# A change to a kernel

A Trainium2 kernel in raw Bass. Each change is traced through the code before it is run; then its result is given, and at the end why.

## The inputs

From the reference program:

~~~python
D_MODEL = 1024
BATCH = 1
SEQ = 512
DEPTH = 2
HEAD_DIM = 64
EPS = 1e-6
N_BRANCH = 3
CONV_WIDTH = D_MODEL
CONV_KERNEL = 31
RET_HEADS = 4
RET_QK_DIM = D_MODEL // RET_HEADS
RET_V_DIM = 2 * RET_QK_DIM
RET_CHUNK = 128
RET_THETA = 10000.0
ATTN_HEADS = D_MODEL // HEAD_DIM
ATTN_KV_HEADS = 4
ATTN_WINDOW = 128
ATTN_BLOCK = 128
ROPE_THETA = 500000.0
ROPE_DIM = HEAD_DIM // 4
IN_SPLITS = (
    2 * CONV_WIDTH,
    CONV_WIDTH,
    RET_HEADS * RET_QK_DIM,
    RET_HEADS * RET_QK_DIM,
    RET_HEADS * RET_V_DIM,
    RET_HEADS * RET_V_DIM,
    ATTN_HEADS * HEAD_DIM,
    ATTN_KV_HEADS * HEAD_DIM,
    ATTN_KV_HEADS * HEAD_DIM,
    ATTN_HEADS * HEAD_DIM,
    N_BRANCH * D_MODEL,
)
IN_WIDTH = sum(IN_SPLITS)
DEPTH_2 = 1
CHUNK = 64
GM_BLOCK = 128
GM_GROUP_DIM = 128
GM_WIDTH = D_MODEL
GM_GROUPS = GM_WIDTH // GM_GROUP_DIM
HG_DK = 128
HG_DV = 128
HG_HEADS = D_MODEL // 128
HG_KWIDTH = HG_HEADS * HG_DK
HG_WIDTH = HG_HEADS * HG_DV
HG_CHUNK = 16
def setup_inputs(seed=0):
    out = dict(first_inputs(seed))
    for name, value in second_inputs(seed + 1).items():
        if name != "x":
            out[name + "_2"] = value
    return out
def setup_inputs(seed=0):
    import zlib
    import numpy as np
    out = dict(_drawn_inputs(seed))
    spreads = {}
    factors = {'conv_b': 3.066,
     'conv_ln_g': 5.144,
     'conv_ln_b': 5.909,
     'q_norm_g': 8.0,
     'k_norm_g': 8.0,
     'attn_sink': 8.0}
    for name, (base, spread) in spreads.items():
        noise = np.random.default_rng([zlib.crc32(name.encode()), seed]).standard_normal(out[name].shape)
        drawn = base * np.exp(spread * noise) if base else spread * noise
        out[name] = __import__('jax').numpy.asarray(drawn.astype(out[name].dtype))
    for name, factor in factors.items():
        out[name] = (out[name] * factor).astype(out[name].dtype)
    return out
~~~

## The kernel

This version passes the check below. Parts that the changes do not touch are left out, as marked.

~~~python
import concourse.bass as bass
from concourse import mybir
from contextlib import ExitStack
P = 128
T = 512
PRIMED = 1
D = 1024
NT = D // P
DEPTH = 2
TAPS = 31
PAD = TAPS // 2
CUTS = (14, 18, 22, 26, TAPS)
# ... lines 13 to 21 left out
LAYER_GROUPS = 39
LAYER_USES = 43
GLU, QKV0, RET, RET3, ATT, ATT_OUT, CONV_GATE, CONV_OUT, RET_GATE, W_OUT = (
# ... lines 25 to 29 left out
C_NORM, C_CB, C_CG, C_CLB = 0, 8, 16, 24
C_DW = 32
C_BG = C_DW + 8 * TAPS
C_QG, C_KG = C_BG + 24, C_BG + 25
C_SINK = C_BG + 26
C_RD = C_SINK + 16
NVEC = C_RD + 8
B_LN0, B_IN, B_GM, B_LB, B_OG, B_LN1, B_LN2, B_PLE = 0, 16, 80, 96, 112, 120, 136, 152
NVEC2 = 160
U_SIZE = 14208
U_A, U_B, U_C, U_VT, U_SG, U_T, U_VF, U_DT = 0, 2048, 4096, 6144, 8192, 10240, 12288, 13312
def build(nc, ins, out, xsave):
    f32, f32r, i16, i32 = mybir.dt.float32, mybir.dt.float32r, mybir.dt.int16, mybir.dt.int32
    A = mybir.ActivationFunctionType
    O = mybir.AluOpType
    AX = mybir.AxisListType.X
    ctx = ExitStack()
    with ctx:
        def sb(name, shape, dt=f32):
            return ctx.enter_context(nc.sbuf_tensor(name, shape, dt))
        raw = sb("raw", [P, 2, NT * P])
        whi = sb("whi", [P, 4, NT * P], f32r)
        wlo = sb("wlo", [P, 4, NT * P], f32r)
        hhi = sb("hhi", [P, NT, T], f32r)
        hlo = sb("hlo", [P, NT, T], f32r)
        zhi = sb("zhi", [P, NT, T], f32r)
        zlo = sb("zlo", [P, NT, T], f32r)
        cv = sb("cv", [P, NT, VW])
        yr = sb("yr", [P, NT, T])
        tab = sb("tab", [P, 2, T])
        amask = sb("amask", [P, 3 * P])
        ident = sb("ident", [P, P])
        ones = sb("ones", [P, P])
        blk64 = sb("blk64", [P, P])
        rot = sb("rot", [P, P])
        vec = sb("vec", [P, NVEC])
        vec2 = sb("vec2", [P, NVEC2])
        dist = sb("dist", [P, 896], i16)
        sm = sb("sm", [P, 112])
        lbs = sb("lbs", [P, 40])
        U = sb("U", [P, U_SIZE])
        gem = ctx.enter_context(nc.psum_tensor("gem", [P, 4, T], f32))
# ... lines 72 to 93 stand in the diff
        KT, VTK = tiles(11 * T, 4, P), tiles(12 * T, 4, P)
        KES, QDS = (dict(zip(SEGMENTS, [first] + [U[:, n * T:(n + 1) * T] for n in rest]))
                    for first, rest in ((KE, (14, 16, 18)), (QD, (15, 17, 19))))
        SS = tiles(20 * T, 3, P)
        at, DEC, KF, QF = 21 * T, {}, {}, {}
        for w in SEGMENTS:
            DEC[w], KF[w], QF[w] = (U[:, a:a + T // w] for a in range(at, at + 3 * T // w, T // w))
            at += 3 * T // w
        OH, OSQ, HT = (U[:, n * T:(n + 1) * T] for n in (22, 23, 24))
        VG = XC = tiles(0, 8)
        MG2 = PL = tiles(U_C, 8)
        SGB = tiles(U_SG, 4)
        GW = U[:, U_SG + 1024:U_SG + 2048].rearrange("p (a b) -> p a b", a=NT)
# ... lines 107 to 115 stand in the diff
        raw_in = [sem(f"raw_in{i}") for i in range(2)]
        hi_done, lo_done, slab_done = sem("hi_done"), sem("lo_done"), sem("slab_done")
        evac = [sem(f"evac{b}") for b in range(4)]
        const_in, x_in, x_out, tab_in, vec_in = (sem(n) for n in ("const_in", "x_in", "x_out", "tab_in", "vec_in"))
        gm_in, gb_in, p_in, out_done = (sem(n) for n in ("gm_in", "gb_in", "p_in", "out_done"))
        consts, passed = sem("consts"), sem("passed")
        sq_ready, sq_used, rstd = sem("sq_ready"), sem("sq_used"), sem("rstd")
        ln_mean, ln_cent, pre_ready = sem("ln_mean"), sem("ln_cent"), sem("pre_ready")
        h_ready, z_ready = sem("h_ready"), sem("z_ready")
        layer_done, out_ready = sem("layer_done"), sem("out_ready")
        lg_ready, dt_arg, dt_ready, roped = sem("lg_ready"), sem("dt_arg"), sem("dt_ready"), sem("roped")
        vt_done, vt_ready, score_done, st_ready = (sem(n) for n in ("vt_done", "vt_ready", "score_done", "st_ready"))
        pv_done, o_ready = sem("pv_done"), sem("o_ready")
        osum, omean, ocent, osq, ossq, ovar, orstd = (sem(n) for n in (
# ... lines 130 to 137 stand in the diff
        lb_arg, lb_exp, lb_ready = (sem(n) for n in ("lb_arg", "lb_exp", "lb_ready"))
        f_ready, lf_ready, scan_done, gap_ready, eb_ready, gap_exp, ke_ready, qd_ready = (sem(n) for n in (
            "f_ready", "lf_ready", "scan_done", "gap_ready", "eb_ready", "gap_exp", "ke_ready", "qd_ready"))
        klev_ready, lev_ready = sem("klev_ready"), sem("lev_ready")
        hg_t, hg_tr, hg_sc, hg_sel, hg_p, hg_up, hg_inter = (sem(n) for n in (
            "hg_t", "hg_tr", "hg_sc", "hg_sel", "hg_p", "hg_up", "hg_inter"))
        hg_osq, hg_var, hg_rstd = sem("hg_osq"), sem("hg_var"), sem("hg_rstd")
        vn_ready, vn_t, vnt_ready, gm_done, gm_read = (sem(n) for n in (
            "vn_ready", "vn_t", "vnt_ready", "gm_done", "gm_read"))
        sg_used = sem("sg_used")
        block = ctx.enter_context(nc.Block())
        def apart(eng):
            eng.sem_inc(passed, 1)
        @block.sync
        def _(sp):
            W = ins["slabs"]
            for s in range(2):
                sp.dma_start(raw[:, s, :], W[s]).then_inc(raw_in[s], 16)
            with sp.Fori(1, N_SLABS // 2) as g:
                for s in range(2):
                    sp.wait_ge(lo_done, g * 2 + (s - 1))
                    sp.dma_start(raw[:, s, :], W[g * 2 + s]).then_inc(raw_in[s], 16)
# ... lines 160 to 165 left out
        def _(pool):
            pool.memset(ones[:, :], 1.0).then_inc(consts, 1)
            pool.memset(EPS, RMS_EPS).then_inc(consts, 1)
            pool.memset(EPS5, LN_EPS).then_inc(consts, 1)
            pool.memset(ONE, 1.0).then_inc(consts, 1)
            pool.memset(cv[:, :, 0:PAD], 0.0).then_inc(consts, 1)
# ... lines 172 to 179 stand in the diff
            for k in range(N_SLABS % 4):
                low(N_SLABS // 4, k)
        @block.tensor
        def _(pe):
            pe.sem_inc(slab_done, 1)
            pe.sem_inc(sq_used, 1)
            pe.wait_ge(consts, 1)
            pe.wait_ge(const_in, 16 * 6)
            def gemm(G, k, outs, first=None):
                pe.wait_ge(lo_done, G * 4 + (k + 1))
                for bank, uses, terms in outs:
                    pe.wait_ge(evac[bank], uses + PRIMED)
                    for n, (r, hi, lo) in enumerate(terms):
                        if first is not None:
                            pe.wait_ge(first[0], first[1] + (n + 1))
                        wh = whi[:, k % 4, r * P:(r + 1) * P]
                        wl = wlo[:, k % 4, r * P:(r + 1) * P]
# ... lines 197 to 199 left out
                        mm = pe.matmul(o, wl, hi, start=False, stop=(n == len(terms) - 1))
                mm.then_inc(slab_done, 1)
            def full(G, k, uses, hi, lo, n=NT, first=None, k0=0):
                gemm(G, k, [(k % 4, uses + (k - k0) // 4, [(r, hi[:, r, :], lo[:, r, :]) for r in range(n)])], first)
            def hslab(G, k, uses, first=None, k0=0):
                full(G, k, uses, hhi, hlo, first=first, k0=k0)
            def zslab(G, k, uses, first=None, n=NT, k0=0):
                full(G, k, uses, zhi, zlo, n, first, k0)
            def abreast(G, ks, uses, first, k0=0):
                for k in ks:
                    pe.wait_ge(lo_done, G * 4 + (k + 1))
                    pe.wait_ge(evac[k % 4], uses + (k - k0) // 4 + PRIMED)
                for r in range(NT):
                    pe.wait_ge(h_ready, first + (r + 1))
                    for k in ks:
                        wh, wl = (w[:, k % 4, r * P:(r + 1) * P] for w in (whi, wlo))
# ... lines 216 to 218 left out
                        mm = pe.matmul(o, wl, hhi[:, r, :], start=False, stop=(r == NT - 1))
                        if r == NT - 1:
                            mm.then_inc(slab_done, 1)
# ... lines 222 to 224 left out
            def layer(L):
                g0, u0 = L * LAYER_GROUPS, L * LAYER_USES
# ... lines 227 to 245 left out
                def turn(hd, v):
                    pe.wait_ge(vt_ready, L * 18 + hd * 4 + max(v - 1, 0) + PRIMED)
                    for tb in range(4):
                        mm = pe.transpose(xp[:, 2 + v % 2, tb * P:(tb + 1) * P],
                                          VF[:, v % 2, tb * P:(tb + 1) * P], ident[:, :])
                    mm.then_inc(vt_done, 1)
                def scores(hd, j):
# ... lines 253 to 258 left out
                    for r in range(2):
                        mm = pe.matmul(xp[:, 2 + j % 2, :], QK[:, 2 + r, j * P:(j + 1) * P], QK[:, r, :],
                                       start=(r == 0), stop=(r == 1))
                    mm.then_inc(score_done, 1)
                def pv(hd, v):
                    if v == 0:
                        pe.wait_ge(st_ready, L * 16 + hd * 4 + 4)
                    for j in range(4):
                        mm = pe.matmul(xp[:, v, :], VT[:, j, v * P:(v + 1) * P], ST[:, j, :],
# ... lines 268 to 312 left out
                hslab(G + 1, 0, u + 1)
                mean(3)
                hslab(G + 1, 1, u + 1)
                hslab(G + 1, 2, u + 1)
                var(3)
                hslab(G + 1, 3, u + 1)
                for v in range(2):
                    pe.wait_ge(evac[2 + v], u + 2 + PRIMED)
                    for tb in range(4):
                        mm = pe.transpose(xp[:, 2 + v, tb * P:(tb + 1) * P],
                                          VF[:, v, tb * P:(tb + 1) * P], ident[:, :])
                    mm.then_inc(vt_done, 1)
# ... lines 325 to 405 stand in the diff
                with pe.Fori(2, 4) as it:
                    branch_out(G + it, u + it)
                pe.wait_ge(cssq, L + 1)
                pe.matmul(xp[:, 1, :], ones[:, :], TT[:, 0, :], start=True, stop=True).then_inc(cvar, 1)
                with pe.Fori(0, 2) as it:
                    for k in range(4):
                        hslab(g0 + (it + CONV_GATE[0]), k, u0 + (it + CONV_GATE[1]))
                with pe.Fori(0, 4) as it:
                    branch_out(g0 + (it + CONV_OUT[0]), u0 + (it + CONV_OUT[1]), (z_ready, L * 40 + 24 + PRIMED))
                with pe.Fori(0, 2) as it:
                    for k in range(4):
                        hslab(g0 + (it + RET_GATE[0]), k, u0 + (it + RET_GATE[1]))
# ... lines 418 to 422 left out
            def ln_stats(n, src, ready):
                for i in range(NT):
                    ready(i)
                    mm = pe.matmul(xp[:, 0, :], ones[:, :], src(i), start=(i == 0), stop=(i == NT - 1))
                mm.then_inc(ln_mean, 1)
# ... lines 428 to 438 left out
            def head_products(p, G, u):
                def rows(a, b):
                    for n in range(a, b):
                        k, r = n // NT, n % NT
                        if r == 0:
                            pe.wait_ge(lo_done, G * 4 + (k + 1))
                            pe.wait_ge(evac[k], u + PRIMED)
                        wh, wl = (w[:, k, r * P:(r + 1) * P] for w in (whi, wlo))
                        pe.matmul(gem[:, k, :], wh, hhi[:, r, :], start=(r == 0), stop=False)
                        pe.matmul(gem[:, k, :], wh, hlo[:, r, :], start=False, stop=False)
                        mm = pe.matmul(gem[:, k, :], wl, hhi[:, r, :], start=False, stop=(r == NT - 1))
                        if r == NT - 1:
                            mm.then_inc(slab_done, 1)
                def score(bank, keys, queries):
                    for tb in range(4):
                        c = slice(tb * P, (tb + 1) * P)
                        mm = pe.matmul(xp[:, bank, c], keys[:, c], queries[:, c], start=True, stop=True)
# ... lines 456 to 458 left out
                for n, src in enumerate((KES[P], VFH)):
                    for tb in range(4):
                        mm = pe.transpose(xp[:, n, tb * P:(tb + 1) * P], src[:, tb * P:(tb + 1) * P], ident[:, :])
# ... lines 462 to 498 left out
            def branch_out(G, u, first=None):
                hslab(G, 0, u)
                zslab(G, 1, u, first)
                hslab(G, 2, u)
                zslab(G, 3, u)
# ... lines 504 to 556 left out
        def _(act):
# ... lines 558 to 570 left out
            def tick(G, k):
                high(G, k + 3)
                act.wait_ge(slab_done, G * 4 + (k + 1) + PRIMED)
            def read(k, dst, func, bias=0.0, scale=1.0, bank=None):
                b = k % 4 if bank is None else bank
                act.activation(dst, gem[:, b, :], func, bias=bias, scale=scale).then_inc(evac[b], 1)
            def log_exp():
                act.preload_act_table_set("natural_log_exp_and_others")
# ... lines 579 to 585 left out
            def layer(L):
# ... lines 587 to 666 left out
                act.dma_start(tab[:, :, :], ins["tab_att"]).then_inc(tab_in, 16)
# ... lines 668 to 674 left out
                inv_sqrt(RS, xp[:, 1, :], T, EPS, orstd)
                tick(G + 1, 3)
                read(3, VF[:, 1, :], A.Copy)
                for v in range(2):
                    act.wait_ge(vt_done, L * 18 + 16 + v + 1)
                    act.activation(VTA[:, :, v * P:(v + 1) * P],
                                   xp[:, 2 + v, :].rearrange("p (a b) -> p a b", a=4), A.Copy)\
                        .then_inc(vt_ready, 1)
                for k in range(4):
                    high(G + 2, k + 3)
                def a_inv(n):
# ... lines 686 to 736 stand in the diff
                    with act.Fori(0, 4) as it:
                        G, u = g0 + (it + ph[0]), u0 + (it + ph[1])
                        for k in range(4):
                            tick(G, k)
                            if k % 2 == 0:
                                act.wait_ge(evac[k + 1], u + PRIMED)
                                read(k, SG[:, k // 2, :], A.Sigmoid, bias=vec[:, bass.ds(it * 2 + (base + k // 2), 1)])
                def merged(use):
                    act.wait_ge(evac[1], u0 + use + PRIMED)
                    act.wait_ge(evac[3], u0 + use + PRIMED)
                act.preload_act_table(A.Sigmoid)
# ... lines 748 to 753 left out
                with act.Fori(0, 2) as it:
                    for k in range(4):
                        tick(g0 + (it + CONV_GATE[0]), k)
                        i = it * 4 + k
                        act.wait_ge(z_ready, L * 40 + 24 + it * 4 + PRIMED)
                        read(k, SG[:, k, :], A.Silu)
                        act.wait_ge(cn, L * 8 + i + 1)
                        act.activation(TT[:, 2 + k % 2, :], TT[:, k % 2, :], A.Silu,
                                       bias=vec[:, bass.ds(i + C_CLB, 1)], scale=vec[:, bass.ds(i + C_CG, 1)])\
                            .then_inc(cs, 1)
                act.preload_act_table(A.Sigmoid)
                act.wait_ge(z_ready, L * 40 + 32 + PRIMED)
                gate_ticks(CONV_OUT, C_BG)
                merged(RET_GATE[1])
                with act.Fori(0, 2) as it:
                    for k in range(4):
                        tick(g0 + (it + RET_GATE[0]), k)
                        act.wait_ge(z_ready, L * 40 + 32 + it * 4 + PRIMED)
# ... lines 772 to 779 left out
            act.dma_start(tab[:, :, :], ins["tab_hg"]).then_inc(tab_in, 16)
# ... lines 781 to 933 left out
        def _(dve):
# ... lines 935 to 942 left out
            def split(hi, lo, src, count):
                dve.tensor_copy(hi, src)
                dve.drain()
                tt(lo, src, hi.bitcast(f32), O.subtract).then_inc(count, 1)
            def layer(L):
# ... lines 948 to 1030 left out
                def add_out(G, u, i=None):
                    for k in range(4):
                        product(G, k)
                        for j in range(2):
                            b, o = (2 * k + j) % 4, 2 * k + j
                            tt(yr[:, o, :], gem[:, b, :], yr[:, o, :], O.add).then_inc(evac[b], 1)
# ... lines 1037 to 1066 left out
                G, u = g0 + RET3[0], u0 + RET3[1]
                decay_arg(3)
                mask_scores(3)
                dve.drain()
                conv(6)
                sum4(OT, o_ready, L * 16 + 16, osum)
                center(3)
                dve.drain()
# ... lines 1075 to 1157 stand in the diff
                    tt(acc, get(0), get(1), O.add)
                    for i in range(2, NT):
                        dve.drain()
                        last = tt(acc, acc, get(i), O.add)
                    return last
                G, u = g0 + ATT_OUT[0], u0 + ATT_OUT[1]
# ... lines 1164 to 1177 left out
                for i in range(1, NT):
                    tt(TT[:, 1 + i % 2, :], y[i], y[i], O.mult)
                    dve.drain()
                    last = tt(TT[:, 0, :], TT[:, 0, :], TT[:, 1 + i % 2, :], O.add)
                last.then_inc(cssq, 1)
# ... lines 1183 to 1186 left out
                with dve.Fori(0, 2) as it:
                    for k in range(4):
                        i = it * 4 + k
                        tt(TT[:, k % 2, :], cv[:, i, PAD:PAD + T], RS, O.mult).then_inc(cn, 1)
                        product(g0 + (it + CONV_GATE[0]), k)
                        dve.wait_ge(evac[k], u0 + (it + CONV_GATE[1] + 1) + PRIMED)
# ... lines 1193 to 1197 left out
                with dve.Fori(0, 4) as it:
                    for k in (1, 3):
                        i = it * 2 + k // 2
                        product(g0 + (it + CONV_OUT[0]), k)
                        dve.wait_ge(evac[k - 1], u0 + (it + CONV_OUT[1] + 1) + PRIMED)
# ... lines 1203 to 1415 left out
            for n in FF_GROUPS:
# ... lines 1417 to 1427 left out
                with dve.Fori(0, 2) as it:
                    for k in range(2, 6):
                        product(Gp + (it + (2 + m0 // 4)), k)
                        y = cv[:, it * 4 + (k - 2), 0:T]
                        tt(y, gem[:, k % 4, :], y, O.add).then_inc(evac[k % 4], 1)
# ... lines 1433 to 1440 left out
def kernel(**inputs):
# ... lines 1442 to 1447 left out
    def put(tiles):
        slabs.append(tiles.reshape(tiles.shape[0], P, NT * P))
    heads = [8 * p + 4 * h + m for p in range(2) for m in range(4) for h in range(2)]
    perm = np.concatenate([np.arange(64 * h, 64 * h + 64) for h in heads])
    for l in range(DEPTH):
# ... lines 1453 to 1456 left out
        aq = _matmul_layout(a["w_in"][l][:, o:o + D][:, perm])
        ak, av = w[80:82], w[82:84]
        ag = _matmul_layout(a["w_in"][l][:, 84 * P:92 * P][:, perm])
# ... lines 1460 to 1463 left out
        def qkv(h):
            put(rq[2 * h:2 * h + 2])
            put(rk[2 * h:2 * h + 2])
            put(rv[4 * h:4 * h + 4])
        wr = a["w_ret_out"][l].reshape(HEADS, 4, P, 4, 2, P)
        def ret_out(h):
            put(wr[h].transpose(2, 1, 3, 0, 4))
        qkv(0)
        for h in range(HEADS):
            put(rg[4 * h:4 * h + 4])
            if h < HEADS - 1:
                qkv(h + 1)
            else:
# ... lines 1477 to 1485 stand in the diff
            put(gl[16 + i:17 + i])
            put(wa[i:i + 1])
        put(conv_gate)
        for i in range(NT):
            put(gl[i:i + 1])
            put(wc[i:i + 1])
        put(gl[8:16])
        put(_matmul_layout(a["w_out"][l]))
# ... lines 1494 to 1513 left out
    for n in FF_GROUPS:
# ... lines 1515 to 1517 left out
        part = np.zeros((NT, P, NT, P), f)
# ... lines 1519 to 1543 left out
    rot = np.zeros((P, P), f)
# ... lines 1545 to 1550 left out
    part, col = np.arange(P)[:, None], np.arange(P)[None, :]
    bad = f(-1e30)
    amask = np.zeros((P, 3 * P), f)
# ... lines 1554 to 1580 left out
~~~

## The check

Each version is built for the chip and then run in the instruction-level simulator with its race detector on. The run must end, and the outputs must be finite and agree with the reference within bounds. A version can fail by a data race, a semaphore race, a deadlock, NaN or inf, wrong values, a read of memory that it has not written, or a refusal by the build. The simulator fills memory that was never written with NaN and refuses most reads of bytes that still belong to an earlier tile.

## Change 1, to the kernel above

~~~diff
--- before.py
+++ after.py
@@ -72,22 +72,34 @@
         xp = ctx.enter_context(nc.psum_tensor("xp", [P, 4, T], f32))
         def tiles(off, n, w=T):
             return U[:, off:off + n * w].rearrange("p (a b) -> p a b", a=n)
-        def sbank(b):
-            return (xp[:, 0, :], xp[:, 1, :], gem[:, 0, :])[b % 3]
-        def tbank(b):
-            return (xp[:, 2, :], gem[:, 1, :])[b % 2]
+        def width(n):
+            return 3 * P if n in (1, 2) else 2 * P
+        def scores_of(s, n):
+            first, second = (0, 1) if s < 8 else (2, 3)
+            if n in (0, 3):
+                c = (n // 3) * 2 * P
+                return gem[:, first, c:c + 2 * P]
+            return gem[:, second, 0:3 * P] if n == 1 else xp[:, 2, 0:3 * P]
+        def turned_of(n):
+            return {0: xp[:, 0, 0:2 * P], 3: xp[:, 0, 2 * P:4 * P], 1: xp[:, 1, 0:3 * P], 2: xp[:, 0, 0:3 * P]}[n]
         QK, OT, ST, SG, TT, VF = (tiles(U_A, 4), tiles(U_B, 4), tiles(U_C, 4), tiles(U_SG, 4),
                                   tiles(U_T, 4), tiles(U_VF, 2))
         VT = tiles(U_VT, 4)
         DT = U[:, U_DT:U_DT + 896]
         RS = U[:, U_DT:U_DT + T]
-        KA, KP = tiles(U_A, 2), U[:, U_A + 1024:U_A + 1536]
+        KA = tiles(U_A, 2)
         VTA = tiles(U_VT, 4, 256)
-        VP = tiles(U_VT + 1024, 4, P)
-        QR = tiles(U_B, 4)
-        PB = tiles(U_C, 3, 384)
-        PT = tiles(U_C + 1152, 2, 384)
-        ZT = tiles(U_VF, 2)
+        QR = [U[:, a:a + T] for a in (U_B, U_B + T, U_B + 2 * T, U_B + 3 * T,
+                                      U_A + 2 * T, U_A + 3 * T, U_C, U_C + T)]
+        NORMED = [KA[:, 0, :], KA[:, 1, :]] + QR
+        RT = [U[:, a:a + T] for a in (U_C + 2 * T, U_C + 3 * T, U_VT + 2 * T)]
+        BLOCKS = (0, 3, 1, 2)
+        PBS = [{n: U[:, a + c:a + c + width(n)] for n, c in zip(BLOCKS, (0, 2 * P, 4 * P, 7 * P))}
+               for a in (U_T, U_T + 10 * P)]
+        PTA, PTB, PTC = U[:, U_C + 2 * T:U_C + 3 * T], U[:, U_C + 3 * T:U_C + 3 * T + 3 * P], \
+            U[:, U_VT + 2 * T:U_VT + 2 * T + 3 * P]
+        PTS = {0: PTA[:, 0:2 * P], 3: PTA[:, 2 * P:4 * P], 1: PTB, 2: PTC}
+        ZT = [U[:, U_VT + 3 * T:U_VT + 4 * T], U[:, U_VF + T:U_VF + 2 * T]]
         MG, XN = tiles(U_A, 8), tiles(U_C, 8)
         F1, F2, BC, EB, ENB, E3, QS, KD = (U[:, n * T:(n + 1) * T] for n in range(8))
         KE, QD, VFH, SMK = (U[:, n * T:(n + 1) * T] for n in (8, 9, 10, 13))
@@ -107,9 +119,9 @@
         GB = U[:, U_T + 1024:U_T + 2048].rearrange("p (a b) -> p a b", a=NT)
         VNT = tiles(U_VF, 2)
         GW2 = tiles(U_SG + 1024, 2)
-        NEGLG, SK, NSK, DW = sm[:, 0:8], sm[:, 8:16], sm[:, 16:24], sm[:, 24:56]
+        NEGLG, NSK, DW = sm[:, 0:8], sm[:, 8:24], sm[:, 24:56]
         EPS, EPS5, ONE = sm[:, 56:57], sm[:, 57:58], sm[:, 58:59]
-        MX, NM, RSUM, ES, DEN, REC = (sm[:, c:c + 3] for c in (59, 62, 65, 68, 71, 74))
+        MX, NM, RSUM, ES, DEN, REC = (sm[:, c:c + 4] for c in (59, 63, 67, 71, 75, 79))
         LB, OML, NBF, LBT = lbs[:, 0:8], lbs[:, 8:16], lbs[:, 16:24], lbs[:, 24:40]
         def sem(name):
             return ctx.enter_context(nc.semaphore(name))
@@ -130,8 +142,8 @@
             "osum", "omean", "ocent", "osq", "ossq", "ovar", "orstd"))
         a_sq, a_ssq, a_rs, a_kn, a_rot, a_rope = (sem(n) for n in (
             "a_sq", "a_ssq", "a_rs", "a_kn", "a_rot", "a_rope"))
-        kv_copied, s_done, m_ready, p_exp, p_ready = (sem(n) for n in (
-            "kv_copied", "s_done", "m_ready", "p_exp", "p_ready"))
+        s_done, m_ready, s_read, p_exp, p_ready = (sem(n) for n in (
+            "s_done", "m_ready", "s_read", "p_exp", "p_ready"))
         t_done, t_ready, ao_done, ao_read = (sem(n) for n in ("t_done", "t_ready", "ao_done", "ao_read"))
         csum, cmean, cssq, cvar, crstd, cn, cs = (sem(n) for n in (
             "csum", "cmean", "cssq", "cvar", "crstd", "cn", "cs"))
@@ -172,8 +184,11 @@
             pool.memset(cv[:, :, PAD + T:VW], 0.0).then_inc(consts, 1)
             def low(G, k):
                 pool.wait_ge(hi_done, G * 4 + (k + 1))
-                pool.tensor_tensor(wlo[:, k % 4, :], raw[:, k % 2, :], whi[:, k % 4, :].bitcast(f32),
-                                   O.subtract).then_inc(lo_done, 1)
+                for h in range(2):
+                    c = slice(h * NT * P // 2, (h + 1) * NT * P // 2)
+                    part = pool.tensor_tensor(wlo[:, k % 4, c], raw[:, k % 2, c], whi[:, k % 4, c].bitcast(f32),
+                                              O.subtract)
+                part.then_inc(lo_done, 1)
             with pool.Fori(0, N_SLABS // 4) as G:
                 for k in range(4):
                     low(G, k)
@@ -325,81 +340,113 @@
                 ret_out(G + 2, u + 2, 3)
                 def a_norm(n):
                     pe.wait_ge(a_sq, L * 10 + n + 1)
-                    pe.matmul(xp[:, 0, :], blk64[:, :], TT[:, 0, :], start=True, stop=True).then_inc(a_ssq, 1)
-                def a_turn(n, src):
+                    pe.matmul(xp[:, 0, :], blk64[:, :], RT[0], start=True, stop=True).then_inc(a_ssq, 1)
+                def a_turn(n):
                     pe.wait_ge(a_kn, L * 10 + n + 1)
-                    pe.matmul(xp[:, 1, :], rot[:, :], src, start=True, stop=True).then_inc(a_rot, 1)
-                with pe.Fori(0, 2) as pr:
-                    G, u = g0 + (pr * 2 + ATT[0]), u0 + (pr * 2 + ATT[1])
-                    qn, bn = pr * 5 + 1, L * 64 + pr * 32
-                    hslab(G, 0, u)
-                    a_norm(pr * 5)
-                    hslab(G, 1, u)
-                    a_turn(pr * 5, KP)
-                    a_norm(qn)
-                    for m in range(3):
-                        hslab(G, m + 2, u)
-                        a_turn(qn + m, QR[:, m, :])
-                        a_norm(qn + (m + 1))
-                    hslab(G, 5, u)
-                    a_turn(qn + 3, QR[:, 3, :])
-                    def qk(b):
-                        m, hf, n = b // 8, b // 4 % 2, b % 4
-                        if b == 2:
-                            pe.wait_ge(evac[0], u + 2 + PRIMED)
-                        if b == 0:
-                            pe.wait_ge(kv_copied, L * 2 + pr + 1)
-                            pe.wait_ge(a_rope, L * 10 + qn + 4)
-                        if b >= 3:
-                            pe.wait_ge(p_exp, bn + (b - 2))
+                    pe.matmul(xp[:, 1, :], rot[:, :], NORMED[n], start=True, stop=True).then_inc(a_rot, 1)
+                G, u = g0 + ATT[0], u0 + ATT[1]
+                hslab(G, 0, u)
+                a_norm(0)
+                for k in range(1, 8):
+                    hslab(G, k, u)
+                    a_turn(k - 1)
+                    a_norm(k)
+                def gate_rows(a, b):
+                    for n in range(a, b):
+                        j, r = n // NT, n % NT
+                        k = 8 + j
+                        bank = (2 + j % 2) if j < 4 else j % 2
+                        if r == 0:
+                            pe.wait_ge(lo_done, G * 4 + (k + 1))
+                            pe.wait_ge(evac[bank], u + (2 + j % 4 // 2) + PRIMED)
+                        if n == 32:
+                            pe.wait_ge(s_read, L * 64 + 32)
+                        wh, wl = (w[:, k % 4, r * P:(r + 1) * P] for w in (whi, wlo))
+                        o = gem[:, bank, :]
+                        pe.matmul(o, wh, hhi[:, r, :], start=(r == 0), stop=False)
+                        pe.matmul(o, wh, hlo[:, r, :], start=False, stop=False)
+                        mm = pe.matmul(o, wl, hhi[:, r, :], start=False, stop=(r == NT - 1))
+                        if r == NT - 1:
+                            mm.then_inc(slab_done, 1)
+                def qk(s):
+                    pr, m, hf = s // 8, s // 2 % 4, s % 2
+                    rows = slice(hf * 64, hf * 64 + 64)
+                    pe.wait_ge(a_rope, L * 10 + (3 + pr * 4 + m))
+                    if s == 0:
+                        pe.wait_ge(vt_ready, L * 18 + 18 + PRIMED)
+                    if s % 8 == 0:
+                        pe.wait_ge(evac[2 * pr], u + (2 + 2 * pr) + PRIMED)
+                        pe.wait_ge(evac[2 * pr + 1], u + (2 + 2 * pr) + PRIMED)
+                    for i, n in enumerate(BLOCKS):
+                        if s:
+                            pe.wait_ge(s_read, L * 64 + ((s - 1) * 4 + max(i + 1, 2)))
                         lo, hi = max(n - 1, 0), min(n + 2, 4)
-                        c = (lo - n + 1) * P
-                        pe.matmul(sbank(b)[:, c:c + (hi - lo) * P], QR[hf * 64:hf * 64 + 64, m, n * P:(n + 1) * P],
-                                  KP[hf * 64:hf * 64 + 64, lo * P:hi * P], start=True, stop=True)\
-                            .then_inc(s_done, 1)
-                    def turn_p(b):
-                        n = b % 4
-                        pe.wait_ge(p_ready, bn + (b + 1))
-                        if b == 1:
-                            pe.wait_ge(evac[1], u + 2 + PRIMED)
-                        if b >= 2:
-                            pe.wait_ge(t_ready, bn + (b - 1))
-                        for j in range(max(n - 1, 0), min(n + 2, 4)):
-                            c = j - n + 1
-                            mm = pe.transpose(tbank(b)[:, c * P:(c + 1) * P], PB[:, b % 3, c * P:(c + 1) * P], ident[:, :])
-                        mm.then_inc(t_done, 1)
-                    def a_pv(b):
-                        hf, n = b // 4 % 2, b % 4
-                        pe.wait_ge(t_ready, bn + (b + 1))
-                        if n == 0 and b:
-                            pe.wait_ge(ao_read, (L * 16 + pr * 8) + b // 4)
+                        pe.matmul(scores_of(s, n), QR[pr * 4 + m][rows, n * P:(n + 1) * P],
+                                  KA[rows, pr, lo * P:hi * P], start=True, stop=True).then_inc(s_done, 1)
+                def turn_p(s, blocks):
+                    for n in blocks:
+                        for c in range(width(n) // P):
+                            mm = pe.transpose(turned_of(n)[:, c * P:(c + 1) * P],
+                                              PBS[s % 2][n][:, c * P:(c + 1) * P], ident[:, :])
+                    mm.then_inc(t_done, 1)
+                def turn_first(s):
+                    pe.wait_ge(p_ready, L * 16 + (s + 1))
+                    if s:
+                        pe.wait_ge(t_ready, L * 48 + s * 3)
+                    else:
+                        pe.wait_ge(a_rope, L * 10 + 10)
+                    turn_p(s, (0, 3))
+                    turn_p(s, (1,))
+                def turn_last(s):
+                    pe.wait_ge(t_ready, L * 48 + (s * 3 + 1))
+                    turn_p(s, (2,))
+                def a_pv(s):
+                    pr, hf = s // 8, s % 2
+                    if s:
+                        pe.wait_ge(ao_read, L * 16 + s)
+                    for i, n in enumerate(BLOCKS):
+                        if i != 1:
+                            pe.wait_ge(t_ready, L * 48 + (s * 3 + max(i, 1)))
                         lo, hi = max(n - 1, 0), min(n + 2, 4)
                         for j in range(lo, hi):
-                            c = j - n + 1
+                            c = (j - lo) * P
                             mm = pe.matmul(xp[hf * 64:hf * 64 + 64, 3, n * P:(n + 1) * P],
-                                           VP[:, j, hf * 64:hf * 64 + 64], PT[:, b % 2, c * P:(c + 1) * P],
+                                           VTA[:, j, pr * P + hf * 64:pr * P + hf * 64 + 64], PTS[n][:, c:c + P],
                                            start=(j == lo), stop=(j == hi - 1))
-                        if n == 3:
-                            mm.then_inc(ao_done, 1)
-                    qk(0)
-                    qk(1)
-                    for b in range(32):
-                        if b + 2 < 32:
-                            qk(b + 2)
-                        if b % 16 == 0:
-                            hslab(G, 6 + b // 16, u)
-                        if b >= 2:
-                            a_pv(b - 2)
-                        turn_p(b)
-                    a_pv(30)
-                    a_pv(31)
+                    mm.then_inc(ao_done, 1)
+                for s in range(16):
+                    if s >= 2:
+                        turn_first(s - 2)
+                        gate_rows(4 * s, 4 * s + 2)
+                        turn_last(s - 2)
+                        qk(s)
+                        a_pv(s - 2)
+                        gate_rows(4 * s + 2, 4 * s + 4)
+                    else:
+                        qk(s)
+                        if s == 0:
+                            gate_rows(0, 2)
+                        a_turn(7 + s)
+                        a_norm(8 + s)
+                        gate_rows(2 if s == 0 else 4, 4 if s == 0 else 8)
+                        if s == 1:
+                            a_turn(9)
+                turn_first(14)
+                turn_last(14)
+                hslab(g0 + ATT_OUT[0], 0, u0 + ATT_OUT[1])
+                a_pv(14)
+                turn_first(15)
+                turn_last(15)
+                a_pv(15)
                 def branch_out(G, u, first=None):
                     hslab(G, 0, u)
                     zslab(G, 1, u, first)
                     hslab(G, 2, u)
                     zslab(G, 3, u)
                 G, u = g0 + ATT_OUT[0], u0 + ATT_OUT[1]
-                branch_out(G, u, (z_ready, L * 40 + 16 + PRIMED))
+                zslab(G, 1, u, (z_ready, L * 40 + 16 + PRIMED))
+                hslab(G, 2, u)
+                zslab(G, 3, u)
                 branch_out(G + 1, u + 1)
                 pe.wait_ge(csum, L + 1)
                 pe.matmul(xp[:, 0, :], ones[:, :], TT[:, 0, :], start=True, stop=True).then_inc(cmean, 1)
@@ -686,51 +733,40 @@
                     act.wait_ge(a_ssq, L * 10 + n + 1)
                     inv_sqrt(RS, xp[:, 0, :], 64, EPS, a_rs)
                 act.wait_ge(z_ready, L * 40 + 16 + PRIMED)
-                with act.Fori(0, 2) as pr:
-                    G, u = g0 + (pr * 2 + ATT[0]), u0 + (pr * 2 + ATT[1])
-                    bn = L * 64 + pr * 32
+                G, u = g0 + ATT[0], u0 + ATT[1]
+                for k in range(8):
+                    tick(G, k)
+                    read(k, QR[k], A.Copy)
+                    a_inv(k)
+                def gate_tile(j):
+                    act.preload_act_table(A.Silu)
+                    tick(G, 8 + j)
+                    if j >= 4:
+                        act.wait_ge(ao_read, L * 16 + (2 * (j - 4) + 2))
+                    read(8 + j, SG[:, j % 4, :], A.Silu, bank=(2 + j % 2) if j < 4 else j % 2)
                     log_exp()
-                    for k in range(4):
-                        tick(G, k)
-                        read(k, QR[:, k, :], A.Copy)
-                        a_inv(pr * 5 + k)
-                    act.preload_act_table(A.Silu)
-                    for m in range(2):
-                        tick(G, 4 + m)
-                        read(m, SG[:, m, :], A.Silu)
-                        if m == 0:
-                            log_exp()
-                            a_inv(pr * 5 + 4)
-                            act.preload_act_table(A.Silu)
-                    log_exp()
-                    def exps(b):
-                        n = b % 4
-                        lo, hi = max(1 - n, 0) * P, min(5 - n, 3) * P
-                        act.wait_ge(m_ready, bn + (b + 1))
-                        if b >= 3:
-                            act.wait_ge(t_done, bn + (b - 2))
-                        r = b % 3
-                        act.activation(PB[:, r, lo:hi], sbank(b)[:, lo:hi], A.Exp, bias=NM[:, r:r + 1], scale=0.125,
-                                       accum_out=RSUM[:, r:r + 1])
-                        act.activation(ES[:, r:r + 1], NM[:, r:r + 1], A.Exp,
-                                       bias=SK[:, (b // 8 + b // 4 % 2 * 4):(b // 8 + b // 4 % 2 * 4) + 1])\
-                            .then_inc(p_exp, 1)
-                    def turned_p(b):
-                        n = b % 4
-                        lo, hi = max(1 - n, 0) * P, min(5 - n, 3) * P
-                        act.wait_ge(t_done, bn + (b + 1))
-                        act.activation(PT[:, b % 2, lo:hi], tbank(b)[:, lo:hi], A.Copy).then_inc(t_ready, 1)
-                    exps(0)
-                    exps(1)
-                    for b in range(32):
-                        if b % 16 == 0:
-                            act.preload_act_table(A.Silu)
-                            tick(G, 6 + b // 16)
-                            read(2 + b // 16, SG[:, 2 + b // 16, :], A.Silu)
-                            log_exp()
-                        turned_p(b)
-                        if b + 2 < 32:
-                            exps(b + 2)
+                def exps(s):
+                    c = C_SINK + s // 8 * 8 + s // 2 % 4 + s % 2 * 4
+                    act.wait_ge(m_ready, L * 16 + (s + 1))
+                    if s >= 2:
+                        act.wait_ge(t_done, L * 48 + ((s - 2) * 3 + 3))
+                    for n in BLOCKS:
+                        act.activation(PBS[s % 2][n], scores_of(s, n), A.Exp, bias=NM[:, n:n + 1], scale=0.125,
+                                       accum_out=RSUM[:, n:n + 1]).then_inc(s_read, 1)
+                    act.activation(ES, NM, A.Exp, bias=vec[:, c:c + 1]).then_inc(p_exp, 1)
+                def turned_p(s):
+                    for i, (dst, src) in enumerate(((PTA, xp[:, 0, :]), (PTB, turned_of(1)), (PTC, turned_of(2)))):
+                        act.wait_ge(t_done, L * 48 + (s * 3 + i + 1))
+                        act.activation(dst, src, A.Copy).then_inc(t_ready, 1)
+                for s in range(18):
+                    if s >= 2:
+                        turned_p(s - 2)
+                        if s % 2 == 0:
+                            gate_tile(s // 2 - 1)
+                    if s < 16:
+                        exps(s)
+                    if s < 2:
+                        a_inv(8 + s)
                 act.wait_ge(z_ready, L * 40 + 24 + PRIMED)
                 act.dma_start(XN, xsave[L]).then_inc(x_in, 16)
                 def gate_ticks(ph, base):
@@ -1075,83 +1111,77 @@
                 sum4(ST, osq, L * 16 + 16, ossq)
                 gated(3)
                 add_out(G + 2, u + 2)
-                def square(x, ready=None, n=0):
-                    dve.drain()
-                    if ready is not None:
-                        dve.wait_ge(ready, n)
-                    tt(TT[:, 0, :], x, x, O.mult).then_inc(a_sq, 1)
-                def a_norm_rope(n, x, gcol, then):
+                def square(n):
+                    dve.drain()
+                    if n >= 2:
+                        dve.wait_ge(evac[(n - 2) % 4], u + ((n - 2) // 4 + 1) + PRIMED)
+                    tt(RT[0], NORMED[n], NORMED[n], O.mult).then_inc(a_sq, 1)
+                def a_norm_rope(n):
+                    x, gcol = NORMED[n], C_KG if n < 2 else C_QG
                     dve.wait_ge(a_rs, L * 10 + n + 1)
-                    stt(x, x, gcol, RS, O.mult, O.mult).then_inc(a_kn, 1)
-                    then()
-                    dve.drain()
-                    tt(TT[:, 1, :], x, tab[:, 0, :], O.mult)
+                    stt(x, x, vec[:, gcol:gcol + 1], RS, O.mult, O.mult).then_inc(a_kn, 1)
+                    if n < 9:
+                        square(n + 1)
+                    dve.drain()
+                    tt(RT[1], x, tab[:, 0, :], O.mult)
                     dve.wait_ge(a_rot, L * 10 + n + 1)
-                    tt(TT[:, 2, :], xp[:, 1, :], tab[:, 1, :], O.mult)
-                    dve.drain()
-                    tt(x, TT[:, 1, :], TT[:, 2, :], O.add).then_inc(a_rope, 1)
+                    tt(RT[2], xp[:, 1, :], tab[:, 1, :], O.mult)
+                    dve.drain()
+                    tt(x, RT[1], RT[2], O.add).then_inc(a_rope, 1)
                 dve.drain()
                 dve.wait_ge(tab_in, L * 32 + 32)
                 dve.wait_ge(evac[0], u + 2 + PRIMED)
                 dve.wait_ge(evac[1], u + 2 + PRIMED)
-                dve.wait_ge(vt_ready, L * 18 + 18 + PRIMED)
-                apart(dve)
-                with dve.Fori(0, 2) as pr:
-                    G, u = g0 + (pr * 2 + ATT[0]), u0 + (pr * 2 + ATT[1])
-                    qn, bn = pr * 5 + 1, L * 64 + pr * 32
-                    dve.tensor_copy(KP, KA[:, pr, :])
-                    dve.tensor_copy(SK, vec[:, bass.ds(pr * 8 + C_SINK, 8)])
-                    dve.tensor_copy(VP, VTA[:, :, bass.ds(pr * P, P)]).then_inc(kv_copied, 1)
-                    dve.drain()
-                    ts(NSK, SK, -1.0, None, O.mult)
-                    def square_q(k):
-                        square(QR[:, k, :], evac[k], u + 1 + PRIMED)
-                    square(KP)
-                    a_norm_rope(pr * 5, KP, vec[:, C_KG:C_KG + 1], lambda: square_q(0))
-                    for k in range(4):
-                        a_norm_rope(qn + k, QR[:, k, :], vec[:, C_QG:C_QG + 1],
-                                    (lambda: square_q(k + 1)) if k < 3 else (lambda: None))
-                    dve.drain()
-                    def maxes(b):
-                        n, r = b % 4, b % 3
-                        lo, hi = max(1 - n, 0) * P, min(5 - n, 3) * P
-                        c = b // 8 + b // 4 % 2 * 4
-                        dve.wait_ge(s_done, bn + (b + 1))
+                G, u = g0 + ATT[0], u0 + ATT[1]
+                ts(NSK, vec[:, C_SINK:C_SINK + 16], -1.0, None, O.mult)
+                square(0)
+                for n in range(7):
+                    a_norm_rope(n)
+                def maxes(s):
+                    c = s // 8 * 8 + s // 2 % 4 + s % 2 * 4
+                    for i, n in enumerate(BLOCKS):
+                        lo = P if n == 0 else 0
+                        dve.wait_ge(s_done, L * 64 + (s * 4 + max(i + 1, 2)))
                         apart(dve)
-                        dve.tensor_tensor_reduce(sbank(b)[:, lo:hi], sbank(b)[:, lo:hi], amask[:, lo:hi], 1.0, -3e38,
-                                                 O.add, O.max, MX[:, r:r + 1])
-                        dve.drain()
-                        ts(NM[:, r:r + 1], MX[:, r:r + 1], -0.125, NSK[:, c:c + 1], O.mult, O.min)\
-                            .then_inc(m_ready, 1)
-                    def normalise(b):
-                        n, r = b % 4, b % 3
-                        lo, hi = max(1 - n, 0) * P, min(5 - n, 3) * P
-                        dve.wait_ge(p_exp, bn + (b + 1))
-                        tt(DEN[:, r:r + 1], RSUM[:, r:r + 1], ES[:, r:r + 1], O.add)
-                        dve.drain()
-                        dve.reciprocal(REC[:, r:r + 1], DEN[:, r:r + 1])
-                        dve.drain()
-                        ts(PB[:, r, lo:hi], PB[:, r, lo:hi], REC[:, r:r + 1], None, O.mult).then_inc(p_ready, 1)
-                    def head_out(q):
-                        m, hf = q // 2, q % 2
-                        dve.wait_ge(ao_done, L * 16 + pr * 8 + (q + 1))
-                        if q % 2 == 0:
-                            dve.wait_ge(evac[m], u + 2 + PRIMED)
-                        rows = slice(hf * 64, hf * 64 + 64)
-                        tt(ZT[rows, m % 2, :], xp[rows, 3, :], SG[rows, m, :], O.mult).then_inc(ao_read, 1)
-                        if hf:
-                            dve.drain()
-                            split(zhi[:, pr * 4 + m, :], zlo[:, pr * 4 + m, :], ZT[:, m % 2, :], z_ready)
-                    maxes(0)
-                    maxes(1)
-                    for b in range(32):
-                        normalise(b)
-                        if b + 2 < 32:
-                            maxes(b + 2)
-                        if b % 4 == 1 and b > 1:
-                            head_out(b // 4 - 1)
-                    head_out(7)
-                    dve.drain()
+                        x = scores_of(s, n)
+                        dve.tensor_tensor_reduce(x, x, amask[:, lo:lo + width(n)], 1.0, -3e38,
+                                                 O.add, O.max, MX[:, n:n + 1])
+                    dve.drain()
+                    ts(NM, MX, -0.125, NSK[:, c:c + 1], O.mult, O.min).then_inc(m_ready, 1)
+                def normalise(s):
+                    dve.wait_ge(p_exp, L * 16 + (s + 1))
+                    tt(DEN, RSUM, ES, O.add)
+                    dve.drain()
+                    dve.reciprocal(REC, DEN)
+                    dve.drain()
+                    for n in BLOCKS:
+                        x = PBS[s % 2][n]
+                        last = ts(x, x, REC[:, n:n + 1], None, O.mult)
+                    last.then_inc(p_ready, 1)
+                def head_out(s):
+                    pr, m, hf = s // 8, s // 2 % 4, s % 2
+                    dve.wait_ge(ao_done, L * 16 + (s + 1))
+                    if hf == 0:
+                        dve.wait_ge(evac[(2 - 2 * pr) + m % 2], u + (3 + m // 2) + PRIMED)
+                    rows = slice(hf * 64, hf * 64 + 64)
+                    z = ZT[m % 2]
+                    tt(z[rows, :], xp[rows, 3, :], SG[rows, m, :], O.mult).then_inc(ao_read, 1)
+                    if hf:
+                        dve.drain()
+                        split(zhi[:, pr * 4 + m, :], zlo[:, pr * 4 + m, :], z, z_ready)
+                for s in range(16):
+                    maxes(s)
+                    if s == 0:
+                        a_norm_rope(7)
+                    elif s == 1:
+                        a_norm_rope(8)
+                        a_norm_rope(9)
+                    else:
+                        head_out(s - 2)
+                    normalise(s)
+                head_out(14)
+                head_out(15)
+                dve.drain()
                 conv(7)
                 y = [cv[:, i, PAD:PAD + T] for i in range(NT)]
                 def sum8(get, acc):
@@ -1477,9 +1507,8 @@
                 put(ak)
                 put(av)
             ret_out(h)
-        for p in range(2):
-            put(aq[4 * p:4 * p + 4])
-            put(ag[4 * p:4 * p + 4])
+        put(aq)
+        put(ag)
         wa = _matmul_layout(a["w_attn_out"][l][perm])
         wc = _matmul_layout(a["w_conv_out"][l])
         for i in range(NT):
~~~

### Trace

1. Hunks in order.
- Tiles: `scores_of` uses gem banks 0,1 (s<8) or 2,3 (s>=8), plus xp 2. `turned_of` uses xp 0,1. QR grows to 8 tiles; RT, PBS, PTS and ZT are placed in U.
- `sm`: NSK is 16 columns; MX..REC are 4 columns each, 59..83.
- Semaphores: `kv_copied` goes, `s_read` comes.
- Pool: `low` is split into two halves with one increment.
- PE: both p-loops become one static schedule over 16 heads, with gate slabs interleaved by `gate_rows`.
- ACT: `gate_tile`, `exps`, `turned_p`.
- DVE: `maxes`, `normalise`, `head_out`, all per head.
- Host: all of aq, then all of ag.

2. U offsets. KA is 0..1024, QR[4], QR[5] are 1024..2048, QR[0..3] are 2048..4096, and QR[6], QR[7] are 4096..5120. RT[0], RT[1] are at 5120 and 5632, VTA is 6144..7168, RT[2] is at 7168, ZT[0] at 7680, SG at 8192. PBS[0] is 10240..11520 and PBS[1] 11520..12800. ZT[1] is 12800..13312 and RS 13312..13824. Inside PBS, the offsets 0, 256, 512, 896 with widths 256, 256, 384, 384 end at 1280. Live tiles overlap at two places: PTA/PTB/PTC lie on RT[0..2], and PBS[1] covers VF[0].

3. VF[0]: its last reader is the V transpose. ACT waits `vt_done, L * 18 + 16 + v + 1` before its own later `exps(1)`, so that closes. For RT, `turn_first(0)` waits `a_rope, L * 10 + 10`; the last rope add follows the last reads of RT and xp 1, and PE's norm matmul and ACT's `a_inv(9)` precede it. ACT writes PTA only after the resulting `t_done`.

4. The old contents of U_A, U_B, U_C and SG: does ACT overwrite a retention tile in use? `act.wait_ge(z_ready, L * 40 + 16 + PRIMED)` stands before the QR reads, and the last retention split follows the DVE's uses. The later `add_out` touches yr and gem only.

5. `evac` counts. Eight Q slabs take each bank to u+2. Gates j=0..3 take banks 2,3,2,3 to u+4; j=4..7 take 0,1,0,1 to u+4. `gate_rows` waits u+2 for j=0,1,4,5 and u+3 for j=2,3,6,7, matching. `qk(8)` waits u+4 on banks 2 and 3, that is gates 2 and 3. ATT_OUT starts at u+4, the same 16 slabs as before. `head_out(14)` has pr=1, m=3: bank 1 at u+4, gate 7. Correct.

6. Does a gate overwrite scores? At n=32, PE waits `s_read, L * 64 + 32`: eight heads times four exponentials. Bank 0 and then bank 1 are free of scores by then.

7. Early trips. PE runs slabs 0..7 with `a_turn(k - 1)` and `a_norm(k)`; DVE runs ropes 0..6, and `square(7)` waits evac[1] at u+2, which is read 5. `qk(0)` needs a_rope 3, so both K tiles and Q0 are done, plus evac[0], evac[1] at u+2 and vt_ready for xp 2 and VTA. DVE `maxes(0)` gives m_ready 1. Rope 7 needs a_rs 8 from `a_inv(7)`, already issued, and a_rot from `a_turn(7)` after `qk(0)`. ACT does `exps(0)`, then `a_inv(8)`. At s=1, `qk(1)`, `a_turn(8)`, `a_norm(9)` meet rope 8, `a_inv(9)` follows `exps(1)`, and rope 9 meets `a_turn(9)`. No cycle.

8. Middle trip s=8. PE: `turn_first(6)` needs p_ready 7 and t_ready 18; the gate waits s_read 32 from `exps(7)`, an earlier ACT trip. `turn_last(6)` needs t_ready 19, the first copy of `turned_p(6)`. `qk(8)` needs gate 3, which ACT reads after `turned_p(6)`; its rows ended at s=7. DVE `maxes(8)` then `head_out(6)` needs `a_pv(6)`, whose ao_read 6 comes from `head_out(5)`. It advances.

9. Last trips. After `turn_last(14)`, ATT_OUT slab 0 uses bank 0 once gate 6 is read (ACT s=14). `a_pv(14)` waits ao_read 14 from `head_out(13)`. `turn_first(15)` waits p_ready 16 and t_ready 45. `head_out(14)` needs gate 7, read at ACT s=16 after `turned_p(14)`. `a_pv(15)` waits ao_read 15. Slab 16 is converted by `tick(G, 13)` and slab 17 by `tick(G, 14)`, both ahead of need.

10. Single-buffered statistics: could DVE overwrite NM while ACT reads it? `normalise(s)` waits p_exp s+1, increased by the last activation of `exps(s)`, before `maxes(s + 1)`. RSUM and ES are rewritten only after m_ready for s+1, which follows the read. PBS[s%2] is rewritten after t_done (s-2)*3+3.

11. Score banks. Blocks 0 and 3 share a bank, so DVE waits two s_done before touching either, and PE waits two s_read before rewriting; blocks 1 and 2 wait 3 and 4. Both matmuls start and stop their own groups, and the Trainium skill says a start clears bits over the bank, not data, so the finished block keeps its data. Gate groups left open by `gate_rows` sit in other banks than the scores, so their bits survive.

12. Turned data. xp 0 holds blocks 0 and 3 in all 512 columns, so the full copy into PTA reads written bytes. Block 2 reuses xp 0 after t_ready s*3+1. `a_pv` waits +1, +2, +3 for the matching copies. PTA is rewritten only after `turn_first(s + 1)`, which stands behind `a_pv(s)` on PE; the skill states that matmuls complete in program order.

13. Row tiles: odd heads use partitions 64..127 in the same score bank as even heads, but s_read separates them. xp 3 is guarded by ao_read.

14. Values. The mask slice is P..3P for n=0, 0..2P for n=3, and the whole for the others, as before. Sink column pr*8+m+4*hf agrees with `8 * p + 4 * h + m`. VTA columns pr*P+hf*64 match. NSK is written once per layer and read much later, past drains. Any other uses of `sm` columns 77..83 would be in lines left out.

15. Pool halves: each Q7 core takes its own partitions in instruction order, as the skill describes, so the second half's completion covers the first. Both halves lie within 1024 columns.

16. XN load over U_C after z_ready 24: the last split follows the ZT[0] split on DVE, and ao_done 16 covers the VTA and PT reads. The table preload dropped before the first `a_inv` leaves only Copy activations after the previous `inv_sqrt`, so the set stands.

17. Weighing: no fault found in the printed lines. The riskiest new access is PTA over RT[0], closed by `pe.wait_ge(a_rope, L * 10 + 10)`. The residue is unseen lines and the race detector's view of the Pool pair. The forecast is a pass.

Verdict before the run: it passes the check (chance of passing: 86 in 100).

### Result

The version passed the check. It also gave the right result on a Trainium2 chip.

## Why change 1 passed

A near version failed with a data race:

~~~text
PsumBankConflict: PSUM bank conflict (core 0): DVE READ(xp) and the earlier PE WRITE(xp) both use PSUM bank 5, partitions 0-31, and nothing orders them: the earlier instruction is PE instruction #2451 and engine DVE is only synchronized with PE instructions through #2444.
Prior Instruction I-2107 :  PE Matmult out=[dt.float32@xp_set+768:[[2048, 128], [1, 128]]] in=[dt.float32@ident_set:[[128, 128], [1, 128]], dt.float32@U_set+11008:[[14208, 128], [1, 128]]] start_tensor_calc=True stop_tensor_calc=True is_transpose=True tile_size=(128, 128) tile_position=(0, 0)  update:S[t_done]++1
[cut]
~~~

From that version to this one:

~~~diff
--- before.py
+++ after.py
@@ -394,4 +394,6 @@
                     if s:
                         pe.wait_ge(t_ready, L * 48 + s * 3)
+                    else:
+                        pe.wait_ge(a_rope, L * 10 + 10)
                     turn_p(s, (0, 3))
                     turn_p(s, (1,))
~~~

The weakest point is PSUM bank 5, xp bank 1. There `a_turn(9)` leaves the last rotation for the DVE's `tt(RT[2], xp[:, 1, :], tab[:, 1, :], O.mult)`, and `turn_first(0)` puts the block 1 transposes in the same bank.

On the DVE, `normalise(0)` stands before `a_norm_rope(8)` and `a_norm_rope(9)`. So p_ready reaches 1 while those ropes are still ahead and orders neither of them. The a_kn wait in `a_turn(9)` covers rope 8's read, but in the near version nothing holds the first turn behind rope 9's.

Its message fits: xp offset 768 is bank 1, column 256, and U offset 11008 is 10240 + 512 + 256. Both are the third transpose of block 1 from `PBS[0]`. #2444 is likely `a_turn(9)`, since two, two and three transposes end at #2451. The DVE read is likely rope 9's.

`pe.wait_ge(a_rope, L * 10 + 10)` closes it: the tenth increment comes from rope 9's final add, after that read. For s > 0, `pe.wait_ge(t_ready, L * 48 + s * 3)` covers the bank. The rule, that two engines' accesses to one bank and quadrant need an order, is in both the message and the Trainium skill's PSUM page.

The trace in hindsight. The forecast was right. Step 3 decided it: it ties the a_rope wait to the last reads of "RT and xp 1".

Step 17 misassigns that wait: "PTA over RT[0], closed by" it. RT[0]'s last reader is `a_norm(9)`, already ahead of the turns on PE; the wait is needed for xp 1 and for RT[1] and RT[2] under PTB and PTC.

Step 2's "overlap at two places" is short: ZT[1], 12800 to 13312, also lies on VF[1]. `qk(0)`'s vt_ready wait closes that, since head outputs come later.

Steps 14 and 16 rested partly on left-out lines (other `sm` users, the table set in `inv_sqrt`). The pass settles the first for the simulator, and the chip run gave right results. Step 17's Pool doubt is settled for the race detector.

To carry over. When scratch PSUM banks are reused by a phase that starts before the old one ends, check that the wait before the first new write counts the last old read; a semaphore raised earlier on that reader's queue does not.
